# A change to a kernel

A Trainium2 kernel in raw Bass. Each change is traced through the code before it is run; then its result is given, and at the end why.

## The inputs

From the reference program:

~~~python
D_MODEL = 1024
BATCH = 1
SEQ = 512
DEPTH = 1
D_MIX = D_MODEL
D_LRU = D_MIX // 2
D_CONV = D_MIX - D_LRU
LRU_HEADS = 8
LRU_HEAD_DIM = D_LRU // LRU_HEADS
LRU_CONV_WIDTH = 4
LRU_C = 8.0
LRU_A_MIN = 0.9
LRU_A_MAX = 0.999
CONV_GROUPS = 8
CONV_GROUP_DIM = D_CONV // CONV_GROUPS
CONF_KERNEL = 31
PEER_HEADS = 8
PEER_N_KEYS = 128
PEER_N_EXPERTS = PEER_N_KEYS ** 2
PEER_D_QUERY = 256
PEER_HALF = PEER_D_QUERY // 2
PEER_TOPK = 16
PEER_BLOCK = 128
EPS = 1e-6
DEPTH_2 = 2
N_A_LAYERS = (DEPTH_2 + 1) // 2
N_B_LAYERS = DEPTH_2 - N_A_LAYERS
HEAD_DIM = 64
N_HEADS = D_MODEL // HEAD_DIM
N_KV = 4
GQA_R = N_HEADS // N_KV
KV_DIM = N_KV * HEAD_DIM
NUM_BUCKETS = 32
MAX_DISTANCE = 2048
CMP_BLOCK = 32
CMP_STRIDE = 16
CMP_HIDDEN = 256
SEL_BLOCK = 64
SEL_TOPN = 8
SEL_Q_CHUNK = 16
FORCE_BONUS = 100.0
WIN = 256
BAND_BLOCK = 128
DILATIONS = ((128, 1), (512, 4), (2048, 16))
N_DIL = len(DILATIONS)
FFN_HIDDEN = -(-8 * D_MODEL // (3 * 256)) * 256
RMS_EPS = 1e-6
def setup_inputs(seed=0):
    out = dict(first_inputs(seed))
    for name, value in second_inputs(seed + 1).items():
        if name != "x":
            out[name + "_2"] = value
    return out
def setup_inputs(seed=0):
    import zlib
    import numpy as np
    out = dict(_drawn_inputs(seed))
    spreads = {}
    factors = {'lru_b_rg': 6.112,
     'lru_b_ig': 5.395,
     'beta_lru': 2.999,
     'beta_conv': 2.772,
     'a_b_gate_2': 3.275,
     'a_pe_k_2': 8.0,
     'kv_norm_2': 4.103}
    for name, (base, spread) in spreads.items():
        noise = np.random.default_rng([zlib.crc32(name.encode()), seed]).standard_normal(out[name].shape)
        drawn = base * np.exp(spread * noise) if base else spread * noise
        out[name] = __import__('jax').numpy.asarray(drawn.astype(out[name].dtype))
    for name, factor in factors.items():
        out[name] = (out[name] * factor).astype(out[name].dtype)
    return out
~~~

## The kernel

This version passes the check below. Parts that the changes do not touch are left out, as marked.

~~~python
from contextlib import ExitStack
import numpy as np
import concourse.bass as bass
from concourse import mybir
P = 128
ALU = mybir.AluOpType
ACT = mybir.ActivationFunctionType
F32 = mybir.dt.float32
F32R = mybir.dt.float32r
I32 = mybir.dt.int32
U32 = mybir.dt.uint32
AX_X = mybir.AxisListType.X
T = 512
TT = T // P
D = 1024
DK = D // P
# ... lines 17 to 20 left out
PH, NKEY, TOPK = 8, 128, 16
SLOTS = PH * TOPK
HP = 2 * PH
NH, DH, NKV = 16, 64, 4
GR = NH // NKV
FK = 2816 // P
NBUCKET = 32
NCMP = (T - 32) // 16 + 1
CMP_POS = 32
# ... lines 30 to 38 left out
CMP_LEN, CMP_COLS = 62, 55
# ... lines 40 to 48 left out
for _name, _n in (("mix_g", DK), ("lru_w", LRU_TAPS * LK), ("lru_b", LK), ("b_rg", 2 * LK), ("b_ig", 2 * LK),
                  ("lam", 2 * LK), ("conf_w", CONF_TAPS * LK), ("conf_b", LK), ("conf_g", LK), ("conf_nb", LK),
                  ("beta_lru", LK), ("beta_conv", LK), ("ffn_g", DK), ("fin1_g", DK), ("a_mix_g", DK),
                  ("b_mix_g", DK), ("a_ffn_g", DK), ("b_ffn_g", DK), ("kv_g", DK), ("fin2_g", DK)):
# ... lines 53 to 55 left out
RING = 4
STREAM = (("w_in", 16, DK), ("w_out", 8, DK), ("w_q", 16, DK), ("a_in", 20, DK), ("a_out", 8, DK),
          ("a_up", 44, DK), ("a_down", 16, 11), ("kv", 12, DK), ("b_q", 24, DK), ("b_out", 8, DK),
          ("b_up", 44, DK), ("b_down", 16, 11))
FIRST_UNIT, FIRST_TILE = {}, {}
_u = _o = 0
for _name, _n, _k in STREAM:
    FIRST_UNIT[_name], FIRST_TILE[_name] = _u, _o
    _u += _n
    _o += _n // 2 if _k == 11 else _n
# ... lines 66 to 72 stand in the diff
         ("kv", DK), ("b_mix", DK), ("b_ffn", DK), ("fin2", DK))
STATS = [x for x, _ in NORMS if x != "b_mix"]
NORM_TILES = sum(x for _, x in NORMS)
SPLIT = (("a_in", "a_mix"), ("a_up", "a_ffn"), ("a_down", None), ("kv", "kv"), ("b_q", "b_mix"),
         ("b_up", "b_ffn"), ("b_down", None))
def spread(ap, n):
    return ap.unsqueeze(len(ap.shape)).broadcast_to(list(ap.shape) + [n])
class Steps:
    def __init__(self, eng, sem):
        self.eng, self.sem, self.base, self.k = eng, sem, 0, 0
    def do(self, ins):
        ins.then_inc(self.sem, 1)
        self.k += 1
    def settle(self, apart=None):
        self.eng.wait_ge(self.sem, self.base + self.k)
# ... lines 88 to 95 left out
        self.before = self.s.base, self.s.k
# ... lines 97 to 104 left out
def program(nc, t):
    with ExitStack() as ctx:
        def sb(name, shape, dtype=F32):
            return ctx.enter_context(nc.sbuf_tensor(name, shape, dtype))
        def sem(name):
            return ctx.enter_context(nc.semaphore(name))
        ps = ctx.enter_context(nc.psum_tensor("ps", [P, 8, 512], F32))
# ... lines 112 to 116 left out
        rstd = sb("rstd", [P, T])
        std = sb("std", [P, T])
        ring = sb("ring", [P, RING, 11 * P])
# ... lines 120 to 123 left out
        tcmp = sb("tcmp", [P, NH, CMP_COLS])
        arena_at = nc.sbuf_base
        arena = sb("arena", [P, ARENA])
        rows_dram = nc.dram_tensor("bias_rows", (NH, ROWLEN), F32).ap()
        ident = consts[:, 0:P]
# ... lines 129 to 137 left out
            def take(self, *shape):
                size = int(np.prod(shape))
                ap = arena[:, self.at:self.at + size]
                self.at += size
                assert self.at <= ARENA, self.at
                names = "abcd"[:len(shape)]
                if len(shape) > 1:
                    ap = ap.rearrange(f"p ({' '.join(names)}) -> p {' '.join(names)}",
                                      **dict(zip(names[:-1], shape[:-1])))
                return ap
        class Pieces:
            def __init__(self, parts):
                self.parts = parts
            def __getitem__(self, at):
                _, x, cols = at
# ... lines 153 to 155 left out
        def bank(b):
            return ps[:, b, :]
        m = Region()
        xpad = m.take(LK, T + LRU_TAPS - 1)
        gpad = m.take(LK, T + CONF_TAPS - 1)
        sigb = m.take(LK, T)
        gelug = m.take(LK, T)
        xc = m.take(LK, T)
        cacc = m.take(LK, T)
        gw = m.take(4 * LK, P)
        rgate = m.take(2, LK, T)
        igate = m.take(2, LK, T)
        tanh_la = m.take(2, LK, T)
        wrk = m.take(2, LK, T)
        lamw = m.take(6, 2 * LK)
        onehot = tanh_la.rearrange("p a b c -> p (a b c)")[:, 0:ROWLEN]
# ... lines 172 to 200 stand in the diff
        hg = a.take(2, 2, 2, 2 * NCMP)
        kcmp = a.take(2, NCMP)
        vcmp = a.take(256)
        gateA = a.take(TT, 3 * NH)
        w2 = a.take(2, 2, DH)
        pe2 = a.take(2, CMP_POS)
        wg = a.take(DK, 3 * NH)
        after = a.at
        w1 = a.take(2, CMP_POS // 2, 256)
        cin = a.take(2, NKV, NCMP * 16)
        a2 = Region(after)
        pA, ptA = a2.take(3, 2 * 928), a2.take(2, 16 * P)
        mxA, denA, invA = a2.take(3, 2, 3), a2.take(3, 2, 3), a2.take(3, 2, 3)
        assert max(a.at, a2.at) <= ARENA - 4 * 11 * P
# ... lines 215 to 222 left out
        at = [arena_at + 4 * f.at + 4 * x for x in (0, FK * T)] + [arena_at + 4 * (ARENA - 11 * P * x) for x in (4, 2)]
# ... lines 224 to 233 left out
        x_in, vec_in, const_in, gw_in, onehot_in, rel_in = (sem(x) for x in (
            "x_in", "vec_in", "const_in", "gw_in", "onehot_in", "rel_in"))
        w_landed = [sem(f"w_landed{j}") for j in range(RING)]
        unit_done = sem("unit_done")
        tile_drained = sem("tile_drained")
        split_hi, split_lo = sem("split_hi"), sem("split_lo")
        n_split_hi, n_split_lo = sem("n_split_hi"), sem("n_split_lo")
        gated_ready, hid_hi_ready, hid_ready = sem("gated_ready"), sem("hid_hi_ready"), sem("hid_ready")
        sq_ready, ms_ready, std_ready, n_ready = sem("sq_ready"), sem("ms_ready"), sem("std_ready"), sem("n_ready")
        dve_step, act_step = sem("dve_step"), sem("act_step")
        rel_neg, row_ready, row_copied, rows_stored = sem("rel_neg"), sem("row_ready"), sem("row_copied"), sem("rows_stored")
        gw_zero, pads, gb_in = sem("gw_zero"), sem("pads"), sem("gb_in")
        sigb_ready, glu_ready, xpad_ready, gelug_ready, xc_ready = (sem(x) for x in (
            "sigb_ready", "glu_ready", "xpad_ready", "gelug_ready", "xc_ready"))
        gates_ready, gates_read, a_ready, w_ready, root_ready = (sem(x) for x in (
            "gates_ready", "gates_read", "a_ready", "w_ready", "root_ready"))
        lam_in, lam_e, lam_u, lam_ln, lam_c = (sem(x) for x in ("lam_in", "lam_e", "lam_u", "lam_ln", "lam_c"))
        ylru_ready, conv_ready, mean_ready, cen_ready, censq_ready, var_ready, cstd_ready, cn_ready, yconv_ready = (
            sem(x) for x in ("ylru_ready", "conv_ready", "mean_ready", "cen_ready", "censq_ready", "var_ready",
                             "cstd_ready", "cn_ready", "yconv_ready"))
        out_done = sem("out_done")
        def wait_tile(eng, o):
            eng.wait_ge(tile_drained, o - 3)
# ... lines 257 to 270 left out
        def norm_root(act, name):
            act.wait_ge(ms_ready, norm_index[name] + 1)
            act.activation(std[:, :], bank(4), ACT.Sqrt, bias=eps).then_inc(std_ready, 1)
        def norm_mean(pe, name, ones):
            for k in range(dict(NORMS)[name]):
                pe.wait_ge(sq_ready, squared[name] + k + 1)
                mm = pe.matmul(bank(4), ones, sq[:, k, :], start=k == 0, stop=k == dict(NORMS)[name] - 1)
            mm.then_inc(ms_ready, 1)
# ... lines 279 to 281 left out
        def norm_scale(dve, step, name, src, gain, dst, again=False, split=False):
            if not again:
                dve.wait_ge(std_ready, norm_index[name] + 1)
                step.do(dve.reciprocal(rstd[:, :], std[:, :]))
                step.settle()
            for k in range(len(src)):
                dve.scalar_tensor_tensor(out=dst[k], in0=src[k], scalar=col(gain, k), in1=rstd[:, :],
                                         op0=ALU.mult, op1=ALU.mult).then_inc(n_ready, 1)
                if split and k >= 2:
                    split_rest(dve, name, k - 2)
            if split:
                for k in range(len(src) - 2, len(src)):
# ... lines 294 to 321 stand in the diff
                body(i)
        split_units, split_tiles = {}, {}
        for name, norm in SPLIT:
            split_units[name] = sum(u for x, u, _ in STREAM if x in split_units)
            if norm:
                split_tiles[norm] = DK * len(split_tiles)
        def split_rests(pool, name):
            _, units, kt = next(s for s in STREAM if s[0] == name)
            with pool.Fori(0, units // RING) as i:
                for j in range(RING):
                    pool.wait_ge(split_hi, split_units[name] + RING * i + j + 1)
                    pool.tensor_tensor(w_lo[:, j % 2, 0:kt * P], ring[:, j, 0:kt * P], w_hi[:, j % 2, 0:kt * P],
                                       ALU.subtract).then_inc(split_lo, 1)
        def act_stage(act, name, norm, *drains):
            _, units, kt = next(s for s in STREAM if s[0] == name)
            u0, rounds = FIRST_UNIT[name], units // RING
            def hi(i, no):
                j = no % RING
                act.wait_ge(w_landed[j], 16 * (u0 // RING + 1 + i + no // RING))
                act.wait_ge(unit_done, u0 + RING * i + no - 1)
                act.copy(w_hi[:, j % 2, 0:kt * P], ring[:, j, 0:kt * P]).then_inc(split_hi, 1)
            def body(i, drain, last=False):
                for j in range(RING):
                    if not last or j + 2 < RING:
                        hi(i, j + 2)
                    if drain:
                        drain(i, j)
# ... lines 349 to 352 left out
            ends = [x for x, _ in drains[1:]] + [rounds - 1]
            for (start, drain), end in zip(drains, ends):
                with act.Fori(start, end) as i:
                    body(i, drain)
            body(rounds - 1, drain, last=True)
        def split_input(act, norm):
            for k in range(DK):
                act.wait_ge(n_ready, norm_tiles[norm] + k + 1)
                act.copy(n_hi[:, k, :], n[:, k, :]).then_inc(n_split_hi, 1)
        def stream_split(pe, name, hi, lo):
            _, units, kt = next(s for s in STREAM if s[0] == name)
            o0, c0, two = FIRST_TILE[name], split_units[name], kt == 11
            with pe.Fori(0, units // RING) as i:
                for j in range(RING):
                    if two and j % 2 == 0:
                        pe.wait_ge(tile_drained, o0 + 2 * i + j // 2 - 1)
                    elif not two:
                        wait_tile(pe, o0 + RING * i + j)
                    pe.wait_ge(split_lo, c0 + RING * i + j + 1)
                    for k in range(kt):
                        x, cols = k + kt * (j % 2) if two else k, slice(k * P, (k + 1) * P)
                        for part, (w, r) in enumerate(((w_hi, hi), (w_hi, lo), (w_lo, hi))):
                            mm = pe.matmul(bank(j // 2 if two else j), w[:, j % 2, cols], r[:, x, :],
                                           start=k == 0 and part == 0 and not (two and j % 2),
                                           stop=k == kt - 1 and part == 2 and not (two and not j % 2))
                    mm.then_inc(unit_done, 1)
        def unit_full(eng, name, i, j):
            eng.wait_ge(unit_done, FIRST_UNIT[name] + RING * i + j + 1)
        def add_residual(dve, name):
            kt = next(s for s in STREAM if s[0] == name)[2]
            per, tiles = (2, 2) if kt == 11 else (1, RING)
            with dve.Fori(0, DK // tiles) as i:
                for j in range(tiles):
                    unit_full(dve, name, i, per * j + per - 1)
                    tile = h[:, bass.ds(tiles * i + j, 1), :].rearrange("p a t -> p (a t)")
                    dve.tensor_tensor(tile, bank(j), tile, ALU.add).then_inc(tile_drained, 1)
        def residual_ready(eng, name):
            return lambda k: eng.wait_ge(tile_drained, FIRST_TILE[name] + k + 1)
        def group_std(c):
            return sq[:, LK + c, :]
# ... lines 393 to 441 stand in the diff
            def turn_sum(tt):
                for q in range(2):
                    pe.wait_ge(acc_ready, 2 * tt + q + 1)
# ... lines 445 to 454 stand in the diff
            norm_mean(pe, "fin1", ones_d)
        def peer_act(act):
            norm_squares(act, "ffn", hs, residual_ready(act, "w_out"))
            norm_root(act, "ffn")
# ... lines 459 to 475 stand in the diff
                for q in range(2):
# ... lines 477 to 493 stand in the diff
            for p in range(2):
                step.do(dve.max(topv[:, p, 0:8], scur[:, p, :]))
            step.settle(apart)
            yield
            for p in range(2):
# ... lines 499 to 508 left out
            step.do(dve.tensor_tensor(cand, spread(topv[:, 0, :], TOPK),
# ... lines 510 to 538 left out
            step.do(dve.tensor_reduce(pick, hot, AX_X, ALU.add))
            step.settle()
            dve.scalar_tensor_tensor(out=expert_id[:, tt, TOPK * i:TOPK * i + TOPK],
# ... lines 542 to 546 left out
        def gates(dve, step, tt, i):
            dve.wait_ge(ex_done, tt * ROUNDS + i + 1)
            step.do(dve.tensor_reduce(sm[:, 0:1], ex, AX_X, ALU.add))
            step.settle()
            step.do(dve.reciprocal(sm[:, 1:2], sm[:, 0:1]))
            step.settle()
# ... lines 553 to 583 stand in the diff
                    part = h[:, 4 * q:4 * q + 4, P * tt:P * tt + P]
# ... lines 585 to 597 stand in the diff
            weights(dve, ALL_GROUPS - 1)
            add_sum(TT - 1)
            norm_scale(dve, step, "fin1", hs, "fin1_g", hs)
        def peer_pool(pool):
# ... lines 602 to 619 stand in the diff
            x = "ab".index(l)
            norm_mean(pe, f"{l}_ffn", ones_d)
            pe.wait_ge(n_split_lo, split_tiles[f"{l}_ffn"] + DK)
            stream_split(pe, f"{l}_up", n_hi, n_lo)
            pe.wait_ge(tile_drained, FIRST_TILE[f"{l}_up"] + 2 * FK)
            pe.wait_ge(hid_ready, FK * (x + 1))
            stream_split(pe, f"{l}_down", hid_hi, hid_lo)
        def swiglu_act(act, l):
            act.wait_ge(unit_done, FIRST_UNIT[f"{l}_out"] + DK)
            norm_squares(act, f"{l}_ffn", hs, residual_ready(act, f"{l}_out"))
            norm_root(act, f"{l}_ffn")
            o0 = FIRST_TILE[f"{l}_up"]
            def silus(i, j):
                if j % 2 == 0:
                    unit_full(act, f"{l}_up", i, j)
                    act.wait_ge(tile_drained, o0 + 4 * i + j - 2)
                    act.activation(silu[:, j // 2, :], bank(j), ACT.Silu).then_inc(silu_ready[l], 1)
            act_stage(act, f"{l}_up", f"{l}_ffn", (0, silus))
            act_stage(act, f"{l}_down", None, (0, None))
        def swiglu_dve(dve, step, l):
            x = "ab".index(l)
            norm_scale(dve, step, f"{l}_ffn", hs, f"{l}_ffn_g", ns, split=True)
            with dve.Fori(0, FK // 2) as i:
                for pr in range(2):
# ... lines 644 to 646 left out
                    dve.tensor_tensor(gated[:, pr, :], silu[:, pr, :], bank(2 * pr + 1), ALU.mult).then_inc(tile_drained, 2)
                    hi, lo = (y[:, bass.ds(2 * i + pr, 1), :].rearrange("p a t -> p (a t)") for y in (hid_hi, hid_lo))
                    dve.wait_ge(tile_drained, FIRST_TILE[f"{l}_up"] + 4 * i + 2 * pr + 2)
# ... lines 650 to 662 left out
        for L in (LA, LB):
            (L.scores_ready, L.bank_read, L.max_ready, L.exp_done, L.inv_ready, L.scaled, L.scaled_rest, L.turned,
             L.pt_copied, L.last_copied, L.pv_done, L.o_drained) = (sem(f"{x}_{L.name}") for x in (
# ... lines 666 to 735 left out
        def attn_pe(pe, L):
            bank_of = {}
            def scores(s):
                for x, (name, half) in enumerate(PE_ORDER[L.name]):
                    b = branches(L, s, half)[name]
                    if s:
                        pe.wait_ge(L.bank_read, PER * (s - 1) + READS_BEFORE[L.name][x])
                    if (name, half) == (0, 0):
                        pe.wait_ge(L.scores_ready, PER * s + 2)
                    pe.matmul(b.scores, b.q, b.keys, start=True, stop=True).then_inc(L.scores_ready, 1)
            def turn(s):
                for c, chunk in enumerate(turn_chunks(L, s)):
# ... lines 748 to 755 left out
                    for x, (_, (at, width, _)) in enumerate(chunk):
                        tr = pe.transpose(ps[0:width, 4 + no % 2, P * x:P * x + P], L.p[:, s % 3, at:at + width], ident)
                    tr.then_inc(L.turned, 1)
            def values(s):
# ... lines 760 to 766 left out
                order, _ = turn_list(L, s)
                sides = [[(x, b) for x, (half, b) in enumerate(order) if half == side] for side in range(2)]
                for y in range(len(sides[0])):
                    for half in range(2):
                        x, (_, width, v) = sides[half][y]
                        mm = pe.matmul(ps[64 * half:64 * half + 64, out_bank(L, it), P * qt:P * qt + P], v,
# ... lines 773 to 784 left out
        def copy_chunk(copy, L, s, c, done):
# ... lines 786 to 788 left out
            if full:
                ins = copy(dst[:, 0:P * full], src[:, 0:P * full])
            if full < len(chunk):
                w = chunk[-1][1][1]
                ins = copy(dst[0:w, P * full:P * len(chunk)], src[0:w, P * full:P * len(chunk)])
            ins.then_inc(done, 1)
        def attn_dve(dve, step, L):
# ... lines 796 to 836 left out
            def scale(s):
# ... lines 838 to 844 left out
                else:
                    pr = L.p[:, s % 3, 0:sum(b.width for b in sides[0].values())]
                    ins = dve.tensor_scalar(pr, pr, L.inv[:, s % 3, 0:1], None, ALU.mult)
# ... lines 848 to 859 left out
        def attn_act(act, L):
            A = L is LA
            def exponentials(s):
# ... lines 863 to 867 left out
                for half in range(2):
                    if not A:
                        n_all = sum(b.width for b in sides[half].values())
                        pr = L.p[:, s % 3, 1280 * half:1280 * half + n_all]
                        ins = act.activation(pr, pr, ACT.Exp, bias=L.mx[:, s % 3, half, 3:4], scale=-1.0,
# ... lines 873 to 875 left out
                    for b in sides[half].values():
                        pr = L.p[:, s % 3, b.at:b.at + b.width]
                        ins = act.activation(pr, pr, ACT.Exp, bias=L.mx[:, s % 3, half, b.slot:b.slot + 1], scale=-1.0,
# ... lines 879 to 897 left out
        def attn_pool(pool, L):
            for s in range(STEPS):
                pool.wait_ge(L.inv_ready, s + 1)
                side = branches(L, s, 1)
                if L is LA:
                    for b in (side["win"], side["cmp"]):
                        pr = L.p[:, s % 3, b.at:b.at + b.width]
                        ins = pool.tensor_scalar(pr, pr, L.inv[:, s % 3, 1, b.slot:b.slot + 1], None, ALU.mult)
                else:
                    pr = L.p[:, s % 3, 1280:1280 + side[0].width + side[1].width]
                    ins = pool.tensor_scalar(pr, pr, L.inv[:, s % 3, 1:2], None, ALU.mult)
# ... lines 909 to 924 left out
        wg_in, w1_in, w2_in, pe_in, tcmp_in = (sem(x) for x in ("wg_in", "w1_in", "w2_in", "pe_in", "tcmp_in"))
# ... lines 926 to 929 left out
        def turn_values(pe, src, first, groups, turned, copied):
            for q in range(2 * groups):
                x, tp = divmod(q, 2)
                if q >= 2:
                    pe.wait_ge(copied, q - 1)
                for j in range(4):
                    tt, gp = 2 * tp + j // 2, j % 2
                    tr = pe.transpose(ps[:, 6 + q % 2, P * j:P * j + P], src[:, first[x] + gp, P * tt:P * tt + P], ident)
                tr.then_inc(turned, 1)
        def copy_values(dve, dst, groups, turned, copied):
            for q in range(2 * groups):
                x, tp = divmod(q, 2)
# ... lines 942 to 952 left out
        def layer_a_pe(pe):
# ... lines 954 to 956 left out
            for tt in range(TT):
                for k in range(DK):
                    mm = pe.matmul(ps[:, 5, 48 * tt:48 * tt + 48], n[:, k, P * tt:P * tt + P], wg[:, k, :],
# ... lines 960 to 966 left out
            for kv in range(2):
                pe.wait_ge(cin_ready, kv + 1)
                for tile in range(2):
                    for p in range(CMP_POS // 2):
                        mm = pe.matmul(ps[:, 2 * kv + tile, 0:NKV * NCMP], w1[:, kv, p, P * tile:P * tile + P],
# ... lines 972 to 980 left out
            for g in range(NKV):
                u, half = divmod(g, 2)
                for tile in range(2):
                    mm = pe.matmul(ps[0:NCMP, 5, 64 * g:64 * g + 64], hg[:, 1, tile, half, NCMP * u:NCMP * u + NCMP],
# ... lines 985 to 994 left out
        def layer_a_act(act):
            norm_squares(act, "a_mix", hs, lambda k: act.wait_ge(n_ready, norm_tiles["fin1"] + k + 1))
            act.wait_ge(n_ready, norm_tiles["fin1"] + DK)
# ... lines 998 to 1007 left out
            act.copy(kcmp, ps[:, 4, 0:62]).then_inc(cmp_copied, 1)
            act.copy(vcmp[0:NCMP, :], ps[0:NCMP, 5, 0:256]).then_inc(cmp_copied, 1)
            attn_act(act, LA)
        def layer_a_dve(dve, step):
# ... lines 1012 to 1015 left out
            dve.wait_ge(pe_in, 16)
            dve.wait_ge(tile_drained, FIRST_TILE["a_in"] + 12)
            for kv in range(2):
                for g in range(NKV):
                    rows = slice(64 * (g % 2), 64 * (g % 2) + 64)
                    for ab in range(2):
                        ins = dve.tensor_tensor(
                            cin[64 * ab:64 * ab + 64, kv, 2 * (g % 2) + g // 2, :].rearrange("p (b c) -> p b c", c=16),
                            proj[rows, 8 + 2 * kv + g // 2, 16 * ab:16 * ab + 16 * NCMP].rearrange("p (b c) -> p b c", c=16),
                            pe2[rows, kv, 16 * ab:16 * ab + 16].unsqueeze(1).broadcast_to([64, NCMP, 16]), ALU.add)
                ins.then_inc(cin_ready, 1)
            dve.wait_ge(gb_in, 16)
            dve.tensor_tensor(gateA, ps[:, 5, 0:TT * 48].rearrange("p (a b) -> p a b", a=TT),
                              gate_bias[:, :].unsqueeze(1).broadcast_to([P, TT, 48]), ALU.add).then_inc(gl_biased, 1)
            copy_values(dve, vtok, 2, vt_turned, vt_copied)
            dve.wait_ge(gate_flipped, 1)
            step.do(dve.tensor_copy(gateA.rearrange("p a b -> p (a b)"), ps[:, 7, 0:TT * 48]))
            step.settle()
            dve.wait_ge(tcmp_in, 128)
# ... lines 1035 to 1050 stand in the diff
            attn_pool(pool, LA)
        def layer_a_sp(sp):
            sp.wait_ge(unit_done, FIRST_UNIT["a_in"] + 20)
            attn_tables(sp, LA)
        def layer_b_pe(pe):
            norm_mean(pe, "kv", ones_d)
            pe.wait_ge(n_split_lo, split_tiles["kv"] + DK)
            stream_split(pe, "kv", n_hi, n_lo)
            pe.wait_ge(tile_drained, FIRST_TILE["kv"] + 12)
            turn_values(pe, kvB, (6, 8, 10), 3, vt_turned_b, vt_copied_b)
            pe.wait_ge(n_split_lo, split_tiles["b_mix"] + DK)
            stream_split(pe, "b_q", n_hi, n_lo)
            pe.wait_ge(tile_drained, FIRST_TILE["b_q"] + 24)
# ... lines 1064 to 1073 left out
        def layer_b_dve(dve, step):
            norm_scale(dve, step, "kv", hs, "kv_g", ns, split=True)
            dve.wait_ge(unit_done, FIRST_UNIT["kv"] + 12)
# ... lines 1077 to 1080 left out
        def layer_b_pool(pool):
            split_rests(pool, "kv")
            split_rests(pool, "b_q")
            pool.wait_ge(tile_drained, FIRST_TILE["b_q"] + 24)
            attn_pool(pool, LB)
        def layer_b_sp(sp):
            sp.wait_ge(tile_drained, FIRST_TILE["b_down"] - 2 * FK - DK)
            attn_tables(sp, LB)
        @block.sync
        def _(sp):
# ... lines 1091 to 1117 left out
        def _(pe):
# ... lines 1119 to 1161 left out
        def _(act):
# ... lines 1163 to 1360 left out
def units(w, order=None):
# ... lines 1362 to 1453 left out
~~~

## The check

Each version is built for the chip and then run in the instruction-level simulator with its race detector on. The run must end, and the outputs must be finite and agree with the reference within bounds. A version can fail by a data race, a semaphore race, a deadlock, NaN or inf, wrong values, a read of memory that it has not written, or a refusal by the build. The simulator fills memory that was never written with NaN and refuses most reads of bytes that still belong to an earlier tile.

## Change 1, to the kernel above

~~~diff
--- before.py
+++ after.py
@@ -66,7 +66,9 @@
 ARENA = 32000
 PAIR = 2
 GROUPS = TOPK // PAIR
-ROWRING = 6
+EARLY_PAIRS, ALL_PAIRS = 4, 7
+EARLY_GROUPS = 44
+DIAGS = 4
 NROWCHUNK = -(-ROWLEN // 512)
 NCONST = 5 * P + TOPK + 1
 NORMS = (("mix", DK), ("conv", LK), ("lru", LK), ("ffn", DK), ("fin1", DK), ("a_mix", DK), ("a_ffn", DK),
@@ -172,29 +174,29 @@
         rowbuf = wrk.rearrange("p a b c -> p (a b c)")[:, 0:ROWLEN]
         relb = m.take(NH)
         e = Region()
-        qT = e.take(HP, T)
-        uv_low = qT.rearrange("p a b -> p (a b)").rearrange("p (s d) -> p s d", s=4)
+        low = e.take(4, 2 * D)
+        qT = low[:, 3, :].rearrange("p (a b) -> p a b", b=T)
         skT = e.take(HP, NKEY)
         s_all = e.take(TT, HP * NKEY)
-        uv_mid = e.take(3, 2 * D)
-        uv_high = n[:, :, :].rearrange("p a b -> p (a b)").rearrange("p (s d) -> p s d", s=2)
-        uv_ring = ring[:, :, :].rearrange("p a b -> p (a b)")[:, 0:4 * D].rearrange("p (s d) -> p s d", s=2)
-        uvrow = [(uv_mid[:, 0, :], uv_mid[:, 1, :]), (uv_mid[:, 2, :], skT.rearrange("p a b -> p (a b)")),
-                 (uv_high[:, 0, :], uv_high[:, 1, :]), (uv_low[:, 0, :], uv_low[:, 1, :]),
-                 (uv_low[:, 2, :], uv_low[:, 3, :]), (uv_ring[:, 0, :], uv_ring[:, 1, :])]
+        mid = e.take(5, 2 * D)
+        high = n[:, :, :].rearrange("p a b -> p (a b)").rearrange("p (s d) -> p s d", s=2)
+        last = ring[:, :, :].rearrange("p a b -> p (a b)")[:, 0:4 * D].rearrange("p (s d) -> p s d", s=2)
+        uvrow = [(low[:, 0, :], low[:, 1, :]), (low[:, 2, :], mid[:, 0, :]), (mid[:, 1, :], mid[:, 2, :]),
+                 (mid[:, 3, :], mid[:, 4, :]), (skT.rearrange("p a b -> p (a b)"), low[:, 3, :]),
+                 (high[:, 0, :], high[:, 1, :]), (last[:, 0, :], last[:, 1, :])]
         ntok = sq[:, :, :].rearrange("p a b -> p (a b)").rearrange("p (s d) -> p s d", s=TT)
-        acc = e.take(D)
-        diag = e.take(ROWRING, PAIR, P)
+        acc = [rstd[:, :], std[:, :]]
+        diag = e.take(DIAGS, PAIR, P)
         scur, swork = e.take(2, NKEY), e.take(2, NKEY)
         cand, cwork = e.take(TOPK, TOPK), e.take(TOPK * TOPK)
-        hot = e.take(2, TOPK, TOPK)
+        hot = arena[:, e.at - 2 * TOPK * TOPK:e.at].rearrange("p (a b c) -> p a b c", a=2, b=TOPK)
         topv, topi, topif = e.take(2, TOPK), e.take(2, TOPK).bitcast(U32), e.take(2, TOPK)
         bestv, pos = e.take(TOPK), e.take(TOPK).bitcast(U32)
         posab, posf = e.take(2, TOPK).bitcast(U32), e.take(2, TOPK)
         pick, ex, sm = e.take(2, TOPK), e.take(TOPK), e.take(4)
         expert_id = e.take(TT, SLOTS).bitcast(I32)
-        gate = e.take(TT, SLOTS)
-        dots, gel = e.take(ROWRING, PAIR), e.take(ROWRING, PAIR)
+        gate = tcmp[:, :, :].rearrange("p a b -> p (a b)")[:, 0:TT * SLOTS].rearrange("p (a b) -> p a b", a=TT)
+        dots, gel = e.take(ALL_PAIRS, PAIR), e.take(ALL_PAIRS, PAIR)
         a = Region()
         proj = a.take(20, T)
         vtok = a.take(2, TT, 256)
@@ -294,28 +296,17 @@
                     split_rest(dve, name, k)
         hs = [h[:, k, :] for k in range(DK)]
         ns = [n[:, k, :] for k in range(DK)]
-        def stream(pe, name, rhs, after=None):
+        def stream(pe, name, rhs):
             _, units, kt = next(s for s in STREAM if s[0] == name)
             u0, o0 = FIRST_UNIT[name], FIRST_TILE[name]
-            two = kt == 11
             def body(i, first=False):
                 for j in range(RING):
-                    o = o0 + 2 * i + j // 2 if two else o0 + RING * i + j
-                    if two and j % 2 == 0:
-                        pe.wait_ge(tile_drained, o - 1)
-                    elif not two and not first:
-                        wait_tile(pe, o)
+                    if not first:
+                        wait_tile(pe, o0 + RING * i + j)
                     pe.wait_ge(w_landed[j], 16 * (u0 // RING + 1 + i))
                     for k in range(kt):
-                        mm = pe.matmul(bank(j // 2 if two else j), ring[:, j, k * P:(k + 1) * P],
-                                       rhs[k + kt * (j % 2) if two else k],
-                                       start=k == 0 and not (two and j % 2), stop=k == kt - 1 and not (two and not j % 2))
+                        mm = pe.matmul(bank(j), ring[:, j, k * P:(k + 1) * P], rhs[k], start=k == 0, stop=k == kt - 1)
                     mm.then_inc(unit_done, 1)
-            if after:
-                for i in range(units // RING):
-                    body(i)
-                    after(i)
-                return
             if u0 == 0:
                 body(0, first=True)
             with pe.Fori(1 if u0 == 0 else 0, units // RING) as i:
@@ -393,49 +384,75 @@
         tok_turned, tok_copied, ntok_ready, sk_in, scores_full, scores_drained = (sem(x) for x in (
             "tok_turned", "tok_copied", "ntok_ready", "sk_in", "scores_full", "scores_drained"))
         ex_ready, ex_done, ids_ready = (sem(x) for x in ("ex_ready", "ex_done", "ids_ready"))
-        uv_landed = [sem(f"uv_landed{p}") for p in range(ROWRING)]
+        uv_landed = [sem(f"uv_landed{p}") for p in range(ALL_PAIRS)]
         dots_ready, gel_ready, diag_ready, uv_used = (sem(x) for x in ("dots_ready", "gel_ready", "diag_ready", "uv_used"))
         acc_full, acc_ready = sem("acc_full"), sem("acc_ready")
         acc_turned, peer_added = sem("acc_turned"), sem("peer_added")
         ROUNDS = PH
         TILE_GROUPS = ROUNDS * GROUPS
         ALL_GROUPS = TT * TILE_GROUPS
+        HEADS_FIRST = 3
+        HEADS_LATE = PH - HEADS_FIRST
+        QU, QO = FIRST_UNIT["w_q"], FIRST_TILE["w_q"]
         def place_of(no):
             tt, x = divmod(no, TILE_GROUPS)
             return tt, x * PAIR
-        def landings(no):
-            return 16 * PAIR * (no // ROWRING + 1)
+        def pair_of(no):
+            return no % EARLY_PAIRS if no < EARLY_GROUPS else (no - EARLY_GROUPS + EARLY_PAIRS) % ALL_PAIRS
+        last_use, landings = {}, []
+        for no in range(ALL_GROUPS):
+            before = last_use.get(pair_of(no))
+            last_use[pair_of(no)] = no
+            landings.append((before, 1 if before is None else landings[before][1] + 1))
         def peer_pe(pe):
             norm_mean(pe, "ffn", ones_d)
             pe.wait_ge(n_ready, norm_tiles["ffn"] + DK)
-            for q in range(2 * TT):
-                if q >= 2:
-                    pe.wait_ge(tok_copied, q - 1)
-                for j in range(4):
-                    tr = pe.transpose(ps[:, 5 + q % 2, P * j:P * j + P], n[:, 4 * (q % 2) + j, P * (q // 2):P * (q // 2) + P],
-                                      ident)
-                tr.then_inc(tok_turned, 1)
-            pe.wait_ge(sk_in, 16)
-            pe.wait_ge(tok_copied, 2 * TT)
-            def scores(i):
-                pe.wait_ge(tile_drained, FIRST_TILE["w_q"] + RING * (i + 1))
-                for tt in range(TT):
-                    if i:
-                        pe.wait_ge(scores_drained, TT * (i - 1) + tt + 1)
+            def queries(hd, x, parts):
+                u = 2 * hd + x
+                if parts[0] == 0:
+                    pe.wait_ge(tile_drained, QO + u - 1)
+                    pe.wait_ge(w_landed[u % RING], 16 * ((QU + u) // RING + 1))
+                for k in parts:
+                    mm = pe.matmul(bank(2 + x), ring[:, u % RING, k * P:(k + 1) * P], ns[k], start=k == 0, stop=k == DK - 1)
+                if parts[-1] == DK - 1:
+                    mm.then_inc(unit_done, 1)
+            def scores(hd):
+                pe.wait_ge(tile_drained, QO + 2 * hd + 2)
+                if hd == 0:
+                    pe.wait_ge(sk_in, 16)
+                else:
+                    pe.wait_ge(scores_drained, 2 * hd)
+                for tp in range(2):
+                    for tt in (2 * tp, 2 * tp + 1):
+                        for x in range(2):
+                            mm = pe.matmul(ps[:, 4 + tp, 256 * (tt % 2) + P * x:256 * (tt % 2) + P * x + P],
+                                           qT[:, (2 * hd + x) % 4, P * tt:P * tt + P], skT[:, 2 * hd + x, :],
+                                           start=True, stop=True)
+                    mm.then_inc(scores_full, 1)
+            def turn_tokens():
+                for q in range(2 * TT):
+                    if q >= 2:
+                        pe.wait_ge(tok_copied, q - 1)
                     for j in range(4):
-                        mm = pe.matmul(ps[:, 4 + tt, P * j:P * j + P], qT[:, 4 * i + j, P * tt:P * tt + P],
-                                       skT[:, 4 * i + j, :], start=True, stop=True)
-                    mm.then_inc(scores_full, 1)
-            stream(pe, "w_q", ns, after=scores)
-            pe.wait_ge(scores_drained, 4 * TT)
+                        tr = pe.transpose(ps[:, 6 + q % 2, P * j:P * j + P],
+                                          n[:, 4 * (q % 2) + j, P * (q // 2):P * (q // 2) + P], ident)
+                    tr.then_inc(tok_turned, 1)
+            for hd in range(HEADS_FIRST):
+                for x in range(2):
+                    queries(hd, x, range(DK))
+                scores(hd)
+                if hd == 0:
+                    turn_tokens()
             def weighted_rows(no):
-                (tt, slot), p = place_of(no), no % ROWRING
+                (tt, slot), p = place_of(no), pair_of(no)
                 if slot == 0 and tt >= 2:
                     pe.wait_ge(acc_ready, 2 * (tt - 1))
+                if slot == 0 and tt == 1:
+                    pe.wait_ge(tile_drained, QO + 16)
                 pe.wait_ge(diag_ready, no + 1)
                 for r in range(PAIR):
                     for q in range(2):
-                        mm = pe.matmul(bank(2 * (tt % 2) + q), diag[:, p, r, :],
+                        mm = pe.matmul(bank(2 * (tt % 2) + q), diag[:, no % DIAGS, r, :],
                                        uvrow[p][r][:, D + 512 * q:D + 512 * q + 512],
                                        start=slot + r == 0, stop=slot + r == SLOTS - 1)
                 mm.then_inc(uv_used, 1)
@@ -445,10 +462,15 @@
                     if tt:
                         pe.wait_ge(peer_added, 2 * (tt - 1) + q + 1)
                     for j in range(4):
-                        tr = pe.transpose(ps[:, 5 + q, P * j:P * j + P], acc[:, P * (4 * q + j):P * (4 * q + j) + P], ident)
+                        tr = pe.transpose(ps[:, 5 + q, P * j:P * j + P], acc[q][:, P * j:P * j + P], ident)
                     tr.then_inc(acc_turned, 1)
             for no in range(ALL_GROUPS):
                 weighted_rows(no)
+                hd, g = divmod(no, GROUPS)
+                if hd < HEADS_LATE and g < 4:
+                    queries(HEADS_FIRST + hd, g // 2, range(4 * (g % 2), 4 * (g % 2) + 4))
+                if hd < HEADS_LATE and g == 5:
+                    scores(HEADS_FIRST + hd)
                 if no >= TILE_GROUPS and no % TILE_GROUPS == 5:
                     turn_sum(no // TILE_GROUPS - 1)
             turn_sum(TT - 1)
@@ -459,17 +481,29 @@
             def exps(i):
                 act.wait_ge(ex_ready, i + 1)
                 act.activation(ex, ex, ACT.Exp).then_inc(ex_done, 1)
-            with act.Fori(0, HP // RING) as i:
-                for j in range(RING):
-                    unit_full(act, "w_q", i, j)
-                    act.copy(qT[:, bass.ds(RING * i + j, 1), :], bank(j)).then_inc(tile_drained, 1)
-                for tt in range(TT):
-                    act.wait_ge(scores_full, TT * i + tt + 1)
-                    act.copy(s_all[:, tt, bass.ds(512 * i, 512)], bank(4 + tt)).then_inc(scores_drained, 1)
-                for x in range(2):
-                    exps(2 * i + x)
+            def keep_queries(hd, x):
+                u = 2 * hd + x
+                act.wait_ge(unit_done, QU + u + 1)
+                if hd >= 2:
+                    act.wait_ge(scores_full, 2 * (hd - 1))
+                act.copy(qT[:, u % 4, :], bank(2 + x)).then_inc(tile_drained, 1)
+            def keep_scores(hd):
+                for tp in range(2):
+                    act.wait_ge(scores_full, 2 * hd + tp + 1)
+                    act.copy(s_all[:, 2 * tp:2 * tp + 2, 256 * hd:256 * hd + 256],
+                             bank(4 + tp).rearrange("p (a b) -> p a b", a=2)).then_inc(scores_drained, 1)
+            for hd in range(HEADS_FIRST):
+                keep_queries(hd, 0)
+                if hd:
+                    exps(hd - 1)
+                keep_queries(hd, 1)
+                keep_scores(hd)
+                if hd == 0:
+                    for q in range(2 * TT):
+                        act.wait_ge(tok_turned, q + 1)
+                        act.copy(ntok[:, q // 2, 512 * (q % 2):512 * (q % 2) + 512], bank(6 + q % 2)).then_inc(tok_copied, 1)
             def gelu(no):
-                p = no % ROWRING
+                p = pair_of(no)
                 act.wait_ge(dots_ready, no + 1)
                 act.activation(gel[:, p, :], dots[:, p, :], ACT.Gelu_apprx_tanh).then_inc(gel_ready, 1)
             def keep_sum(tt):
@@ -477,17 +511,23 @@
                     act.wait_ge(uv_used, TILE_GROUPS * (tt + 1))
                     if tt:
                         act.wait_ge(acc_turned, 2 * tt)
-                    act.copy(acc[:, 512 * q:512 * q + 512], bank(2 * (tt % 2) + q)).then_inc(acc_ready, 1)
+                    act.copy(acc[q], bank(2 * (tt % 2) + q)).then_inc(acc_ready, 1)
             for no in range(ALL_GROUPS):
                 gelu(no)
-                if no < ALL_GROUPS - TILE_GROUPS and no % GROUPS == 4:
-                    exps(no // GROUPS + ROUNDS)
+                hd, g = divmod(no, GROUPS)
+                if hd < HEADS_LATE and g in (3, 5):
+                    keep_queries(HEADS_FIRST + hd, (g - 3) // 2)
+                if hd < HEADS_LATE and g == 7:
+                    keep_scores(HEADS_FIRST + hd)
+                if hd + 2 < TT * ROUNDS and g == 4:
+                    exps(hd + 2)
                 if no >= TILE_GROUPS and no % TILE_GROUPS == 3:
                     keep_sum(no // TILE_GROUPS - 1)
             keep_sum(TT - 1)
             norm_squares(act, "fin1", hs, lambda k: act.wait_ge(peer_added, 2 * TT))
             norm_root(act, "fin1")
         def retrieve(dve, step, tt, i):
+            dve.wait_ge(scores_drained, 2 * (i + 1) if tt == 0 else 2 * PH)
             step.do(dve.tensor_copy(scur.rearrange("p a b -> p (a b)"),
                                     s_all[:, tt, 2 * NKEY * i:2 * NKEY * i + 2 * NKEY]))
             step.settle(apart)
@@ -553,31 +593,28 @@
             step.do(dve.tensor_scalar(gate[:, tt, TOPK * i:TOPK * i + TOPK], ex, sm[:, 1:2], None, ALU.mult))
             step.settle(apart)
         def dot_products(dve, no):
-            (tt, _), p = place_of(no), no % ROWRING
-            dve.wait_ge(uv_landed[p], landings(no))
+            (tt, _), p = place_of(no), pair_of(no)
+            dve.wait_ge(uv_landed[p], 16 * PAIR * landings[no][1])
             for r in range(PAIR):
                 u = uvrow[p][r][:, 0:D]
                 ins = dve.tensor_tensor_reduce(out=u, in0=u, in1=ntok[:, tt, :], scale=1.0, scalar=0.0, op0=ALU.mult,
                                                op1=ALU.add, accum_out=dots[:, p, r:r + 1])
             ins.then_inc(dots_ready, 1)
         def weights(dve, no):
-            (tt, slot), p = place_of(no), no % ROWRING
+            (tt, slot), p = place_of(no), pair_of(no)
             dve.wait_ge(gel_ready, no + 1)
+            if no >= DIAGS:
+                dve.wait_ge(uv_used, no - DIAGS + 1)
             for r in range(PAIR):
-                ins = dve.tensor_scalar(diag[:, p, r, :], ident, gel[:, p, r:r + 1], gate[:, tt, slot + r:slot + r + 1],
+                ins = dve.tensor_scalar(diag[:, no % DIAGS, r, :], ident, gel[:, p, r:r + 1], gate[:, tt, slot + r:slot + r + 1],
                                         ALU.mult, ALU.mult)
             ins.then_inc(diag_ready, 1)
         def peer_dve(dve, step):
             norm_scale(dve, step, "ffn", hs, "ffn_g", ns)
-            for q in range(2 * TT):
-                dve.wait_ge(tok_turned, q + 1)
-                dve.tensor_copy(ntok[:, q // 2, 512 * (q % 2):512 * (q % 2) + 512], bank(5 + q % 2)).then_inc(tok_copied, 1)
-            for i in range(ROUNDS // 2):
-                dve.wait_ge(scores_drained, TT * i + 1)
-                for x in range(2):
-                    for _ in retrieve(dve, step, 0, 2 * i + x):
-                        pass
-            dve.wait_ge(scores_drained, 4 * TT)
+            for i in range(2):
+                for _ in retrieve(dve, step, 0, i):
+                    pass
+            dve.wait_ge(tok_copied, 2 * TT)
             def add_sum(tt):
                 for q in range(2):
                     dve.wait_ge(acc_turned, 2 * tt + q + 1)
@@ -585,13 +622,13 @@
                     dve.tensor_tensor(part, ps[:, 5 + q, :].rearrange("p (a b) -> p a b", a=4), part,
                                       ALU.add).then_inc(peer_added, 1)
             for no in range(ALL_GROUPS):
-                tt, i, g = no // TILE_GROUPS, no // GROUPS % ROUNDS, no % GROUPS
+                tt, hd, g = no // TILE_GROUPS, no // GROUPS, no % GROUPS
                 dot_products(dve, no)
                 if no:
                     weights(dve, no - 1)
-                if tt < TT - 1:
+                if hd + 2 < TT * ROUNDS:
                     if g == 0:
-                        parts = retrieve(dve, step, tt + 1, i)
+                        parts = retrieve(dve, step, *divmod(hd + 2, ROUNDS))
                     next(parts)
                 if tt and no % TILE_GROUPS == 7:
                     add_sum(tt - 1)
@@ -602,18 +639,19 @@
             pool.wait_ge(n_ready, norm_tiles["lru"] + LK)
             pool.dma_start(skT, t["sub_keys"]).then_inc(sk_in, 16)
             def gather(no):
-                (tt, slot), p = place_of(no), no % ROWRING
-                if no >= ROWRING:
-                    pool.wait_ge(uv_used, no - ROWRING + 1)
+                (tt, slot), p = place_of(no), pair_of(no)
+                if landings[no][0] is not None:
+                    pool.wait_ge(uv_used, landings[no][0] + 1)
+                elif p >= EARLY_PAIRS:
+                    pool.wait_ge(scores_full, 2 * PH)
+                    pool.wait_ge(tok_turned, 2 * TT)
                 if no % GROUPS == 0:
                     pool.wait_ge(ids_ready, no // GROUPS + 1)
                 for r in range(PAIR):
                     pool.indirect_dma_start(uvrow[p][r], None, t["peer_uv"],
                                             bass.IndirectOffsetOnAxis(ap=expert_id[:, tt, slot + r:slot + r + 1], axis=0)
                                             ).then_inc(uv_landed[p], 16)
-            gather(0)
-            pool.wait_ge(scores_drained, 4 * TT)
-            for no in range(1, ALL_GROUPS):
+            for no in range(ALL_GROUPS):
                 gather(no)
         silu_ready = {x: sem(f"silu_ready_{x}") for x in "ab"}
         def swiglu_pe(pe, l):
@@ -1035,16 +1073,16 @@
             attn_dve(dve, step, LA)
             add_residual(dve, "a_out")
         def layer_a_pool(pool):
+            pool.wait_ge(peer_added, 2 * TT)
+            pool.dma_start(wg, t["a_gate"]).then_inc(wg_in, 16)
+            pool.dma_start(pe2, t["pe"]).then_inc(pe_in, 16)
+            pool.dma_start(w2, t["w2"]).then_inc(w2_in, 16)
+            pool.dma_start(w1, t["w1"]).then_inc(w1_in, 16)
             pool.wait_ge(rows_stored, 16)
             for x in range(8):
                 src = bass.AP(tensor=rows_dram.tensor, offset=ROW_AT["cmp"] + x,
                               ap=[[CMP_LEN, 16], [ROWLEN, NH], [1, CMP_COLS]])
                 pool.dma_start(tcmp[16 * x:16 * x + 16, :, :], src).then_inc(tcmp_in, 16)
-            pool.wait_ge(peer_added, 2 * TT)
-            pool.dma_start(wg, t["a_gate"]).then_inc(wg_in, 16)
-            pool.dma_start(pe2, t["pe"]).then_inc(pe_in, 16)
-            pool.dma_start(w2, t["w2"]).then_inc(w2_in, 16)
-            pool.dma_start(w1, t["w1"]).then_inc(w1_in, 16)
             split_rests(pool, "a_in")
             pool.wait_ge(tile_drained, FIRST_TILE["a_in"] + 8)
             pool.wait_ge(hc_ready, 4)
~~~

### Trace

1. Hunks in order.
   - Constants: `EARLY_PAIRS, ALL_PAIRS = 4, 7`, `EARLY_GROUPS = 44`, `DIAGS = 4` replace `ROWRING`.
   - Region `e`: `low`, `qT` (four tiles), `mid` of five rows, seven pairs in `uvrow`, `acc` on `rstd`/`std`, `hot` on earlier bytes, `gate` on `tcmp`.
   - `stream` loses its `two` and `after` forms.
   - `peer_pe`: queries and scores per head, five heads mixed into the groups. Banks are 2-3 for queries, 4-5 for scores, 6-7 for tokens.
   - `peer_act`: drains follow the same order and it copies tokens to `ntok`.
   - `retrieve` waits on `scores_drained`; DVE retrieves two heads ahead.
   - `gather` waits by last use.
   - `layer_a_pool` loads `tcmp` after `peer_added`.

2. Space. `low` 8192, `skT` 2048, `s_all` 8192 and `mid` 10240 give 28672. `diag` 1024 gives 29696, `scur`/`swork` 512 give 30208, and `cand`/`cwork` 512 give 30720. Then topv/topi/topif 96, bestv/pos 32, posab/posf 64, pick/ex/sm 52, `expert_id` 512 and dots/gel 28 give 31504. The limit is 32000 words, so 496 words (1984 bytes) remain. `gate` needs 512 of `tcmp`'s 16*55 = 880.

3. `hot` covers columns 30208 to 30720, exactly `cand` and `cwork`. Is `cand` needed after `hot` is written? The tail shows `tensor_reduce(pick, hot, ...)` followed by `settle()`, so the next `retrieve` writes `cand` only after that read. Within one `retrieve`, the lines from `cand` to `hot` are partly left out. The names `pos`, `posab` and `posf` suggest a chain in which `hot` needs the finished positions. One `retrieve` is live at a time. The unseen lines leave a small doubt.

4. Pair rotation. Groups 0 to 43 use `no % 4`. Group 44 gives pair 4, 45 gives 5, 46 gives 6, and 47 gives 0, whose last use was 40. Pair 0's uses 0, 4, ..., 40 are eleven, so group 47 is landing 12 and the wait is 16*2*12. `gather(47)` waits `uv_used` 41. Group 511 gives (467+4) % 7 = 2, previous use 504. Semaphores are per pair, and a pair's next gather follows the use of its previous one, so no two groups share a count in flight.

5. What did the pairs hold before? Pairs 0 to 3 take `low[0..2]` and `mid[0..4]`; `qT` is `low[3]`, columns 6144 to 8192, outside them. Gathers begin after `ids_ready`, which follows the first scores and hence all of `w_out`. Pair 4 takes `skT` and `low[3]`, pair 5 `n`, pair 6 the ring. Their first gathers wait `scores_full` 16 and `tok_turned` 8. The last queries and `scores(7)` precede count 16 on PE, where the Trainium skill says matmuls complete in program order. That closes reads of all four. The sync queue's refill of the ring for `a_in` is left out, but pair 5 already used the ring and its final use still ends with the last groups.

6. Can `gather(44)` deadlock? `scores(7)` is issued at `hd` 4, `g` 5, group 37, before 44. It closes by eight groups.

7. Queries by hand. u=0 waits `QO - 1`: all `w_out` tiles but the one in bank 3 are drained, and bank 2 is used. u=1 waits `QO`. In the loop, u=6 at group 0 waits `QO + 5`, met in ACT's prologue; u=8 at group 8 waits `QO + 7`, met by `keep_queries(3, 0)` at ACT group 3. u=7's parts run at groups 2 and 3, and ACT drains at 5. u=15 runs at groups 34 and 35. Each bank holds one open accumulation: sums in banks 0-1 during token tile 0, queries in 2-3. At group 64 the sums move to 2-3 after `tile_drained` `QO + 16`, so no `first_mm` clears another group's bits.

8. `qT` reuse. `keep_queries(2, 0)` overwrites slot 0 after `scores_full` 2, which is `scores(0)` complete. For head 7 the wait is 12, `scores(5)`. PE's `scores(hd)` waits `QO + 2hd + 2` for both new tiles. Banks 4-5 are rewritten after `scores_drained` 2*hd. Columns 256*(tt%2)+128x match the ACT copy into `s_all[:, 2tp:2tp+2, 256hd:...]`, which DVE reads at 256*i.

9. Progress at head 0. PE passes group 5's weighted rows once DVE has done dot 6 and weights 5, then `scores(3)` needs ACT's drain at its group 5, which needs only PE's group 3. ACT group 7 waits on `scores(3)`, issued at PE group 5. DVE at group 8 needs `scores_drained` 8, from ACT group 7, whose gelu needs dot 7, already issued. In the prologue, DVE's gates for head 0 wait `exps(0)`, which follows `keep_queries(1, 0)`; that needs the token copies, now on ACT itself. The exps count is 2 plus 30, matching 32 heads. No cycle appears.

10. `diag[no % 4]`: weights(4) waits `uv_used` 1, the read of group 0; weights(511) waits 508. PE reads the same index. `gel` and `dots` keep the pair index. For group 4 on pair 0, ACT waits `dots_ready` 5, and dot 4 stands after weights(2), not weights(3). The former use is weights(0), so it is covered. For `dots`, weights(2) had waited `gel_ready` 3, past gelu(0).

11. `acc` on `rstd` and `std`. The norm reads end before the first `diag_ready`, and ACT's `keep_sum(0)` waits `uv_used` 64 behind that. Rewriting waits `acc_turned` 2*tt. At the end `norm_root` writes `std` after `peer_added` 8, and the DVE reciprocal writes `rstd` after `add_sum`'s `acc_turned` 8. Each half is 512 wide, four 128-column transposes.

12. Transposed sums use banks 5 and 6. Bank 5 was last read by `keep_scores(7)` and bank 6 by the token copy. `turn_sum(0)` waits `acc_ready`, from later ACT instructions. The Trainium skill calls ScalarE's queue strict FIFO, and DVE's `scores_drained` 16 wait in head 8's retrieve also reaches PE through `diag_ready` before group 69.

13. `ntok` on `sq`: ACT writes after PE's transposes, which follow the `ffn` mean's reads; DVE waits `tok_copied` 8. `gate` in `tcmp` is read last by weights(511), before `peer_added` 8, and the `tcmp` loads now come behind that wait. `tcmp_in` 128 still gates attention.

14. Mixer bytes under `mid[3..4]`: `wrk` spans 26756 to 30852 and holds `rowbuf`. Is the row store ordered before a gather lands there? The mixer reuses `wrk` after the rows, and the previous region also wrote those columns. The wait itself is left out, so a slight risk stays.

15. Operands: ACT copies PSUM to SBUF in fp32; GpSimd touches no PSUM; indirect gathers stay on Pool. Nothing illegal is seen.

16. Weighing: no printed fault was found. The riskiest new access is the gather over `n`, `skT`, `qT` and the ring while queries run late; `pool.wait_ge(scores_full, 2 * PH)` closes it. Remaining doubt sits in the hidden `hot` chain and hidden sync waits. The forecast is a pass.

Verdict before the run: it passes the check (chance of passing: 80 in 100).

### Result

The version passed the check. It also gave the right result on a Trainium2 chip.

## Why change 1 passed

A near version failed with a data race:

~~~text
RaceCondition: Single-core race (core 0)
WRITE(tcmp) without proper synchronization with prior op READ(tcmp) which is DVE instruction #3024, but this WRITE is only synchronized with DVE instructions through #3019. The current op is SDMA packets on SWDGE queue 0 (qPoolDynamic) engines 0,1,2,3,4,5,6,7,8,9,10,11,12,13,14,15 (#516 on engine 0).
[cut]
~~~

From that version to this one:

~~~diff
--- before.py
+++ after.py
@@ -1074,4 +1074,9 @@
             add_residual(dve, "a_out")
         def layer_a_pool(pool):
+            pool.wait_ge(peer_added, 2 * TT)
+            pool.dma_start(wg, t["a_gate"]).then_inc(wg_in, 16)
+            pool.dma_start(pe2, t["pe"]).then_inc(pe_in, 16)
+            pool.dma_start(w2, t["w2"]).then_inc(w2_in, 16)
+            pool.dma_start(w1, t["w1"]).then_inc(w1_in, 16)
             pool.wait_ge(rows_stored, 16)
             for x in range(8):
@@ -1079,9 +1084,4 @@
                               ap=[[CMP_LEN, 16], [ROWLEN, NH], [1, CMP_COLS]])
                 pool.dma_start(tcmp[16 * x:16 * x + 16, :, :], src).then_inc(tcmp_in, 16)
-            pool.wait_ge(peer_added, 2 * TT)
-            pool.dma_start(wg, t["a_gate"]).then_inc(wg_in, 16)
-            pool.dma_start(pe2, t["pe"]).then_inc(pe_in, 16)
-            pool.dma_start(w2, t["w2"]).then_inc(w2_in, 16)
-            pool.dma_start(w1, t["w1"]).then_inc(w1_in, 16)
             split_rests(pool, "a_in")
             pool.wait_ge(tile_drained, FIRST_TILE["a_in"] + 8)
~~~

The easiest place to break is the new home of `gate`, which now views the first 512 of the 880 words per partition of `tcmp`. The DVE reads it in every `weights(no)` up to `weights(255)`, while `layer_a_pool` later overwrites `tcmp` by eight DMAs.

In the passing order those DMAs stand after `pool.wait_ge(peer_added, 2 * TT)`. Count 8 comes from `add_sum(TT - 1)`, which the DVE issues after `weights(255)`. That sum also waits on `acc_turned`. The chain behind it runs through `acc_ready`, `uv_used` 256 and `diag_ready` 256, so the last read of `gate` has completed.

The near version had only `pool.wait_ge(rows_stored, 16)` there. Its last link to the peer stage was `gather(255)`, on pair 5, last used by group 248, with a wait for `uv_used` 249. That covers `weights` through group 248 and leaves the later ones open. The message fits: WRITE(tcmp) by SDMA against a DVE read #3024, synchronized only through #3019. It does not name the read; a late `weights` read of `gate` is likely. The two differing hunks only move the `peer_added` wait and the four loads ahead of the `tcmp` loads.

The rule is from the code and the message: a DMA write must be ordered after every earlier read of its bytes.

The trace in hindsight. The forecast was right. Step 13 decided it: it takes the last `weights` call as the last read of `gate` and places the `tcmp` loads behind `peer_added` 8. Its number is false, as are those for group 511 in steps 4 and 10: `ALL_GROUPS` is 4 * 64 = 256, so the last group is 255, on pair 5 with previous use 248, and `weights(255)` waits for `uv_used` 252. The orderings argued there stand. Step 16 ranked the late gathers as the riskiest access instead; the wait it quotes is sound.

Step 6 is false in "It closes by eight groups": `scores(7)` is issued at group 37 and 44 - 37 is seven. The conclusion stands.

Steps 3, 5 and 14 rested on left-out lines: the chain from `cand` to `hot`, the ring refill, and the row store under `mid`. The passing run with the race detector settles these for the simulator. For the chip, the stated result shows right output there, not that every ordering holds.

To carry over. When a buffer is moved into bytes that a later DMA fills, find the last read under the new name and check that the DMA's queue waits on a count reached after that read, not only on the DMA's own source.
